# A change to a kernel

A Trainium2 kernel in Tile for eight cores. Each change is traced through the code before it is run; then its result is given, and at the end why.

## The inputs

From the reference program:

~~~python
D_MODEL = 1024
BATCH = 1
SEQ = 256
DEPTH = 1
DEC_BATCH = 1
DEC_SEQ = 1024
PAST_LEN = 128
N_ATTN_HEADS = 8
N_KV_HEADS = 2
ATTN_HEAD_DIM = 64
WINDOW = 128
ATTN_BLOCK = 128
ROPE_THETA = 10000.0
N_GLA_HEADS = 4
GLA_KEY_DIM = 64
GLA_VALUE_DIM = 128
GLA_GATE_RANK = 16
GLA_GATE_NORMALIZER = 16.0
GLA_CHUNK = 64
D_FF = 2816
EPS = 1e-6
ATTN_Q = N_ATTN_HEADS * ATTN_HEAD_DIM
ATTN_KV = N_KV_HEADS * ATTN_HEAD_DIM
GLA_QK = N_GLA_HEADS * GLA_KEY_DIM
GLA_V = N_GLA_HEADS * GLA_VALUE_DIM
MIX_WIDTH = ATTN_Q + GLA_V
IN_SPLIT_OFFSETS = [ATTN_Q, ATTN_Q + ATTN_KV, ATTN_Q + 2 * ATTN_KV, ATTN_Q + 2 * ATTN_KV + GLA_QK, ATTN_Q + 2 * ATTN_KV + 2 * GLA_QK, ATTN_Q + 2 * ATTN_KV + 2 * GLA_QK + GLA_V, ATTN_Q + 2 * ATTN_KV + 2 * GLA_QK + 2 * GLA_V, ATTN_Q + 2 * ATTN_KV + 2 * GLA_QK + 2 * GLA_V + GLA_GATE_RANK]
IN_PROJ_WIDTH = ATTN_Q + 2 * ATTN_KV + 2 * GLA_QK + 2 * GLA_V + 2 * GLA_GATE_RANK
kernel_name = 'hymba_swa_gla_macaron_encoder'
def setup_float32(seed: int = 0) -> dict:
    key = jax.random.key(0)
    ks = jax.random.split(key, 24)
    f32 = jnp.float32
    def w(k, shape, fan_in):
        return jax.random.normal(k, shape, f32) * (fan_in ** -0.5)
    def gain(k, shape):
        return 1.0 + 0.01 * jax.random.normal(k, shape, f32)
    return {
        'x_prompt': jax.random.normal(ks[0], (BATCH, SEQ, D_MODEL), f32),
        'x_sample': jax.random.normal(ks[1], (DEC_BATCH, DEC_SEQ, D_MODEL), f32),
        'norm_ffn1': gain(ks[2], (DEPTH, D_MODEL)),
        'w_ffn1_gate': w(ks[3], (DEPTH, D_MODEL, D_FF), D_MODEL),
        'w_ffn1_up': w(ks[4], (DEPTH, D_MODEL, D_FF), D_MODEL),
        'w_ffn1_down': w(ks[5], (DEPTH, D_FF, D_MODEL), D_FF),
        'norm_mix': gain(ks[6], (DEPTH, D_MODEL)),
        'w_in': w(ks[7], (DEPTH, D_MODEL, IN_PROJ_WIDTH), D_MODEL),
        'attn_sink': 0.5 * jax.random.normal(ks[8], (DEPTH, N_ATTN_HEADS), f32),
        'w_gla_decay_fwd': w(ks[9], (DEPTH, GLA_GATE_RANK, GLA_QK), GLA_GATE_RANK),
        'b_gla_decay_fwd': 0.1 * jax.random.normal(ks[10], (DEPTH, GLA_QK), f32),
        'w_gla_decay_bwd': w(ks[11], (DEPTH, GLA_GATE_RANK, GLA_QK), GLA_GATE_RANK),
        'b_gla_decay_bwd': 0.1 * jax.random.normal(ks[12], (DEPTH, GLA_QK), f32),
        'gla_out_norm': gain(ks[13], (DEPTH, GLA_VALUE_DIM)),
        'w_out': w(ks[14], (DEPTH, MIX_WIDTH, D_MODEL), MIX_WIDTH),
        'norm_ffn2': gain(ks[15], (DEPTH, D_MODEL)),
        'w_ffn2_gate': w(ks[16], (DEPTH, D_MODEL, D_FF), D_MODEL),
        'w_ffn2_up': w(ks[17], (DEPTH, D_MODEL, D_FF), D_MODEL),
        'w_ffn2_down': w(ks[18], (DEPTH, D_FF, D_MODEL), D_FF),
        'norm_final': gain(ks[19], (D_MODEL,)),
    }
def setup_float32(seed=0):
    import zlib
    import numpy as np
    out = dict(_drawn_inputs(seed))
    spreads = {}
    factors = {'norm_ffn1': 8.0,
     'norm_mix': 6.739,
     'attn_sink': 8.0,
     'b_gla_decay_fwd': 4.622,
     'b_gla_decay_bwd': 4.784,
     'gla_out_norm': 8.0,
     'norm_ffn2': 8.0,
     'norm_final': 5.676}
    for name, (base, spread) in spreads.items():
        noise = np.random.default_rng([zlib.crc32(name.encode()), seed]).standard_normal(out[name].shape)
        drawn = base * np.exp(spread * noise) if base else spread * noise
        out[name] = __import__('jax').numpy.asarray(drawn.astype(out[name].dtype))
    for name, factor in factors.items():
        out[name] = (out[name] * factor).astype(out[name].dtype)
    return out
def setup_inputs():
    return {k: jnp.asarray(v).astype(jnp.bfloat16) for k, v in setup_float32(0).items()}
~~~

## The kernel

This version passes the check below. Parts that the changes do not touch are left out, as marked.

~~~python
from contextlib import ExitStack
import numpy as np
import ml_dtypes
from concourse import bass, mybir
from concourse.libnrt import (
    PhysicalAddress,
    get_dma_mask_from_physical,
    logical_to_physical_core_id,
)
BF = mybir.dt.bfloat16
F32 = mybir.dt.float32
I32 = mybir.dt.int32
AF = mybir.ActivationFunctionType
OP = mybir.AluOpType
PE = mybir.EngineType.PE
ACT = mybir.EngineType.Activation
SP = mybir.EngineType.SP
POOL = mybir.EngineType.Pool
NT = 320
ARMS = 128
EPS = 1e-6
SUBS = ((128, 192), (0, 128))
BLK = ((0, 128), (128, 128), (256, 64))
def input_shard_spec():
    tok = (None, ("core_a", "core_b"), None)
    return {
        "x_prompt": tok,
        "x_sample": tok,
# ... lines 29 to 40 left out
def _tables():
# ... lines 42 to 93 left out
    t["idf"] = np.eye(128, dtype=np.float32)
    return t
NWARM = 24
def kernel(tc, ins, outs):
    nc = tc.nc
    V, S, G, T, D = nc.vector, nc.scalar, nc.gpsimd, nc.tensor, nc.sync
    tabs = {k: nc.inline_tensor(a, name="tab_" + k) for k, a in _tables().items()}
    pid = D.partition_id()
    par = pid % 2
    def arm_peer(arm, lg):
        pp = logical_to_physical_core_id(lg, arm.node_id_4, trn_type="TRN2")
        pa = PhysicalAddress.from_phys(pp)
        mask = get_dma_mask_from_physical(arm.pa.phys, pp)
        return dict(pid=pa.pnc, routing_id=pa.rid, dma_engine_mask=mask)
    def incs(arm, src, dst):
        a = logical_to_physical_core_id(src, arm.node_id_4, trn_type="TRN2")
        b = logical_to_physical_core_id(dst, arm.node_id_4, trn_type="TRN2")
        return bin(get_dma_mask_from_physical(a, b)).count("1")
    with ExitStack() as es:
        sb = es.enter_context(tc.sbuf_pool(name="sb", bufs=1))
        wk = es.enter_context(tc.sbuf_pool(name="wk", bufs=2))
        pg = es.enter_context(tc.psum_pool(name="pg", bufs=2))
        pb = es.enter_context(tc.psum_pool(name="pb", bufs=4))
        def bank(name, dt=F32):
            return pb.tile([128, 512 if dt == F32 else 1024], dt, name=name, tag="b")
        def dbank(name):
            return pg.tile([128, 2, 512], F32, name=name, tag="gu")
        ph = [0]
        placed = []
        tags = {}
        def st(shape, dt, name, tag=None, til=None):
            a, b = ph[0], ph[0] if til is None else til
            size = int(np.prod(shape[1:])) * (4 if dt == F32 else 2)
            size = -(-size // 32) * 32
            if tag in tags:
                off = tags[tag]
            else:
                off = 0
                for o, e in sorted((o, e) for o, e, x, y in placed if x <= b and a <= y):
                    if off + size <= o:
                        break
                    off = max(off, e)
                if tag:
                    tags[tag] = off
            placed.append((off, off + size, a, b))
            return sb.tile(shape, dt, name=name, tag=name, offset=off)
        def wt(shape, dt, name, tag):
            return wk.tile(shape, dt, name=name, tag=tag)
        last_mm = [None]
        def keep(t, n):
            for i in range(n):
                T.matmul(t[:, 1, 320:512], lhsT=ones[:], rhs=xm[:, i % 8, 0:192], start=True, stop=True)
        def mm(out, lhsT, rhs, start, stop):
            last_mm[0] = T.matmul(out, lhsT=lhsT, rhs=rhs, start=start, stop=stop)
        def bc(ap, n):
            return ap.unsqueeze(1).to_broadcast([ap.shape[0], n, ap.shape[1]])
        r1 = st([128, 8, NT], BF, "r1", til=9)
        r2 = [st([128, 4, 192], BF, "r2_0", til=9), st([128, 4, 192], BF, "r2_1", til=9), st([128, 8, 128], BF, "r2_2", til=9)]
        r3 = [st([128, 4, 192], BF, f"r3_{i}", til=9) for i in range(2)]
        YP = ((0, 512), (512, 384), (896, 128))
        r3e = [st([128, w], BF, f"r3e_{i}", til=9) for i, (_, w) in enumerate(YP)]
        rk = st([128, 3, NT], BF, "rk", til=9)
        rdc = st([128, 3, 4], F32, "rdc", til=9)
        gr = st([128, 3, 256], BF, "gr", til=9)
        rvt = st([128, 3, 192], BF, "rvt", til=9)
        rv = [rvt[:, j] for j in range(3)]
        fb0 = [st([128, 4, 512], BF, f"fb0{i}", til=9) for i in range(2)]
        fb = [None, st([128, 4, 1024], BF, "fb1", til=9), st([128, 2, 1024], BF, "fb2", til=9)]
        shared = [r1, rk, rdc, gr, rvt, *r2, *r3, *r3e, *fb0, *fb[1:]]
        cc = es.enter_context(
            tc.collective(replica_groups=[list(range(8))], shared_outs=[t[:] for t in shared], sems=24)
        )
        sems = list(cc.sems)
        def pair_sends(pairs):
            js = [(sems.pop(), dst, src) for dst, src in pairs]
            for arm in tc.SwitchCoreId([POOL], n=ARMS):
                peer = dict(
                    pid=arm.pa.pnc ^ 1,
                    routing_id=arm.pa.rid,
                    dma_engine_mask=get_dma_mask_from_physical(arm.pa.phys, arm.pa.phys ^ 1),
                )
                for sem, dst, src in js:
                    cc.remote_dma(dst, src, remote_sem=sem, **peer)
            return [lambda sem=sem, dst=dst: cc.wait_inc(sem, 16, acquire=[dst]) for sem, dst, src in js]
        def pair_send(dst, src):
            return pair_sends([(dst, src)])[0]
        es.enter_context(tc.manual_schedule(engines={PE, ACT, SP, POOL}))
        xs = [st([128, 1024], BF, f"xs{b}") for b in range(2)]
        xp = st([64, 1024], BF, "xp")
        cst = st([128, 1280], BF, "cst", til=9)
        idt = st([128, 128], BF, "idt", til=9)
        ident = idt[:]
        grow1 = st([8, 128], BF, "grow1")
        grow = st([25, 128], BF, "grow")
        def rows8(nm):
            return ins[nm][:].flatten().rearrange("(a b) -> a b", b=128)
        ones = st([128, 128], BF, "ones", til=9)
        V.memset(ones[:], 1.0)
        D.dma_start(out=xs[0][:], in_=ins["x_sample"][0, 0:128, :])
        S.dma_start(out=idt[:], in_=tabs["cst"][:, 0:128])
        G.dma_start(out=grow1[:], in_=rows8("norm_ffn1"))
        D.dma_start(out=xp[:], in_=ins["x_prompt"][0, :, :])
        S.dma_start(out=xs[1][:], in_=ins["x_sample"][0, 128:256, :])
        S.preload_act_table_set("natural_log_exp_and_others")
        FC = ((0, 2), (2, 4), (4, 6), (6, 8), (8, 10), (10, 11))
        def make_gu(i, til):
# ... lines 200 to 209 left out
            def gate(k, f):
                c = [j for j, (a, b) in enumerate(FC) if a <= f < b][0]
                o = (f - FC[c][0]) * 128
                return wg[c][:, k, o : o + 128], wu[c][:, k, o : o + 128]
            return gate, loads
        def make_d(i, til):
            wd = [st([128, 1024], BF, f"w{i}d{k}", til=til) for k in range(11)]
            loads = [(wd[k][:], ins[f"w_ffn{i}_down"][0, k * 128 : k * 128 + 128, :]) for k in range(11)]
            return wd, loads
        gate1, lg1 = make_gu(1, 9)
        wd1, ld1 = make_d(1, 2)
# ... lines 221 to 241 left out
        WK, WKS, WV, WGQ, WGK, WQ, WGG = 32, 160, 288, 608, 736, 864, 1120
# ... lines 243 to 277 left out
        def pump(n):
            for o, i in late[:n]:
                d = D.dma_start(out=o, in_=i)
                tc.add_manual_dep(
                    d.ins,
                    last_mm[0].ins.name,
                    mybir.DependencyInfo(mybir.DependencyClass.Sync, mybir.DependencyReason.DATA),
                    reason="paced weight load",
                )
            del late[:n]
# ... lines 288 to 292 left out
        xq = st([128, 8, NT], BF, "xq", til=1)
        warm = dbank("warm")
        def warmup(n):
            for i in range(n):
                T.matmul(warm[:, i % 2, 0:128], lhsT=ones[:], rhs=ones[:], start=True, stop=True)
        warmup(NWARM)
        tps = [bank("tp", BF) for mi in range(4)]
        tvs = [tp[:, 0 : 2 * NT].rearrange("p (a t) -> p a t", a=2) for tp in tps]
        gps = dbank("gps")
        for src, o, n in ((xs[0], 0, 128), (xp, 256, 64), (xs[1], 128, 128)):
            for m in range(8):
                T.transpose(tvs[m // 2][:, m % 2, o : o + n], src[:, 128 * m : 128 * m + 128], ident[0:n, 0:n])
            if o == 256:
                mm(gps[:, 0, 0:8], grow1[:], ident[0:8, 0:8], True, True)
                V.tensor_copy(out=gain1[:], in_=gps[:, 0, 0:8])
        warmup(6)
        for mi in range(4):
# ... lines 310 to 315 left out
            if mi:
                S.activation(xq[:, m - 1 : m + 1, :], tvs[mi][:], AF.Square)
        for mi in range(4):
            m = 2 * mi
# ... lines 320 to 322 left out
        def rstat(ss, n, name, scale):
            ln = wt([128, NT], F32, "ln", "t1")
            S.activation(ln[:, 0:n], ss, AF.Ln, bias=eps[:], scale=scale)
            r = st([128, n], F32, name, til=ph[0] + (ph[0] == 3))
            S.activation(r[:], ln[:, 0:n], AF.Exp, scale=-0.5)
            return r
        ph[0] = 1
        h1 = st([128, 11, NT], BF, "h1", til=2)
        def gu1(gu, f, w):
            for k in range(8):
                mm(gu[:, w, 0:NT], gate1(k, f)[w], xg[:, k, :], k == 0, k == 7)
        def act1(gu, f):
            tmp = wt([128, 2, NT], BF, "gutmp", "t1")
            V.tensor_tensor(out=tmp[:], in0=gu[:, :, 0:NT], in1=bc(R1[:], 2), op=OP.mult)
            sl = wt([128, NT], BF, "slt", "t2")
            S.activation(sl[:], tmp[:, 0, :], AF.Silu)
            V.tensor_tensor(out=h1[:, f, :], in0=tmp[:, 1, :], in1=sl[:], op=OP.mult)
        g01 = [dbank("gu"), dbank("gu")]
        gu1(g01[0], 0, 0)
        gu1(g01[1], 1, 0)
        ss = bank("ss")
        for k in (0, 1, 2, 3, 4, 5, 6, 7):
            mm(ss[:, 0:NT], ones[:], xq[:, k, :], k == 0, k == 7)
        R1 = rstat(ss[:, 0:NT], NT, "R1", 1.0 / 1024)
        S.preload_act_table_set("silu_and_others")
# ... lines 348 to 351 left out
        for f in range(2, 11):
            gu = dbank("gu")
            gu1(gu, f, 0)
            gu1(gu, f, 1)
            act1(gu, f)
        S.preload_act_table_set("natural_log_exp_and_others")
        ph[0] = 2
# ... lines 359 to 364 left out
        def down1(dn, m, ks):
            for k in ks:
                mm(dn[:, 0:NT], wd1[k][:, 128 * m : 128 * m + 128], h1[:, k, :], k == 0, k == 10)
                if m in (2, 4) and k == 4:
                    pump(2)
        def down1_out(dn, m):
            S.activation(s1[:, m, :], dn[:, 0:NT], AF.Copy, scale=0.5)
            V.scalar_tensor_tensor(
                out=x1[:, m, :], in0=dn[:, 0:NT], scalar=0.5, in1=xT[:, m, :], op0=OP.mult, op1=OP.add
            )
        def recv1(a, b):
            for m in range(a, b):
                V.tensor_tensor(out=x1[:, m, :], in0=x1[:, m, :], in1=r1[:, m, :], op=OP.add)
                if m not in XA:
                    V.tensor_scalar(out=xm[:, m, :], in0=x1[:, m, :], scalar1=gmix[:, m : m + 1], scalar2=None, op0=OP.mult)
        XA = ()
        def sq1(a, b):
            for m in range(a, b):
                if m in XA:
                    S.activation(xm[:, m, :], x1[:, m, :], AF.Copy, scale=gmix[:, m : m + 1])
                S.activation(xmq[:, m, :], x1[:, m, :], AF.Square)
        PIECES = ((0, 2), (2, 4), (4, 6), (6, 7), (7, 8))
        dns = [bank("dn"), bank("dn")]
        for m in range(2):
            down1(dns[m], m, range(10))
# ... lines 390 to 392 left out
        waits = [pair_send(r1[:, 0:2, :], s1[:, 0:2, :])]
        gpb = bank("gpb")
        for pi, (a, b) in enumerate(PIECES[1:], 1):
            for m in range(a, b):
                dn = bank("dn")
                down1(dn, m, range(11))
                down1_out(dn, m)
                if m == 2:
                    mm(gpb[:, 0:25], grow[:], ident[0:25, 0:25], True, True)
                    V.tensor_copy(out=gains[:], in_=gpb[:, 0:25])
            waits.append(pair_send(r1[:, a:b, :], s1[:, a:b, :]))
# ... lines 404 to 420 left out
        ORD = ((2, 1, 0), (0, 1, 2))
        C = st([128, 4, 3], F32, "C")
        diag = st([128, 4, 3, 128], BF, "diag")
        for c in range(4):
            j = ORD[c // 2][0]
            x = 3 * (c // 2) + j
            G.tensor_scalar(out=diag[:, c, j, :], in0=ident, scalar1=gm[:, x : x + 1], scalar2=None, op0=OP.mult)
        pr, ss = bank("pr"), bank("ss2")
        dk = dbank("dk")
        for k in range(8):
            mm(pr[:, 0:NT], win[:, k, 0:128], xm[:, k, :], k == 0, k == 7)
            for j, w in ((0, WK), (1, WKS)):
                mm(dk[:, j, 0:NT], win[:, k, w : w + 128], xm[:, k, :], k == 0, k == 7)
            mm(ss[:, 0:NT], ones[:], xmq[:, k, :], k == 0, k == 7)
        R = rstat(ss[:, 0:NT], NT, "Rm", 1.0 / 1024)
        V.tensor_tensor(out=rT[0:32, :], in0=pr[0:32, 0:NT], in1=R[0:32, :], op=OP.mult)
# ... lines 437 to 442 left out
        def ring(dst, src, half=False):
            sem = sems.pop()
            for arm in tc.SwitchCoreId([POOL], n=ARMS):
                lg = arm.logical
                base, r = lg - lg % 8, lg % 8
                g, p = r // 2, r % 2
                for j in range(3):
                    to = (g + 3 - j) % 4
                    part = (src[:, 0:256] if to > g else src[:, 256:512]) if half else src[:]
                    cc.remote_dma(dst[:, j, :], part, remote_sem=sem, **arm_peer(arm, base + 2 * to + p))
                tot = sum(incs(arm, base + 2 * ((g + j) % 4) + p, lg) for j in (1, 2, 3))
                cc.wait_inc(sem, tot, acquire=[dst[:]])
        ring(rk, kr)
        pump(1)
        nm = st([128, 10], F32, "nm", til=5)
        den = st([128, 10], F32, "den", til=5)
# ... lines 459 to 461 left out
        def kpiece(b, j):
            i = b - 1 + j
            if i < 0:
                return rk[:, 2, 128:256], rv[2][:, 64:128]
            if i > 1:
                return rk[:, 0, 0:128], rv[0][:, 0:64]
            return kr[:, 128 * i : 128 * i + 128], va[:, i, :]
        JO = (0, 2, 1)
        def scores(b, hs):
            us_ = []
            for h in hs:
                e64 = slice(64 * (h % 2), 64 * (h % 2) + 64)
                sp = bank("sp")
                mm(sp[:, 0:256], ident, amask[:, 256 * b : 256 * b + 256], True, False)
                mm(sp[:, 384:385], ident, sinkb[:, h : h + 1], False, False)
                order = [1, 2, 0] if b == 0 else [0, 1, 2]
                for x, j in enumerate(order):
                    mm(
                        sp[:, 128 * JO[j] : 128 * JO[j] + 128], qr[e64, h // 2, 128 * b : 128 * b + 128], kpiece(b, j)[0][e64, :],
                        False, x == 2,
                    )
                us_.append((4 * b + h, sp))
            return us_
        def pscores():
            us_ = []
            for hp in range(2):
                sp = bank("sp")
                mm(sp[:, 64:256], ident, amask[:, 512:704], True, False)
                mm(sp[:, 256:257], ident, sinkb[:, 8 + hp : 9 + hp], False, False)
                for e in range(2):
                    e64 = slice(64 * e, 64 * e + 64)
                    for s in range(4):
                        rhs = kr[e64, 256:320] if s == 0 else rk[e64, s - 1, 256:320]
                        mm(sp[e64, 64 * s : 64 * s + 64], qr[e64, hp, 256:320], rhs, False, s == 3)
                us_.append((8 + hp, sp))
            return us_
        def smax(units, w):
            for u, sp in units:
                V.tensor_reduce(out=nm[:, u : u + 1], in_=sp[:, 0 : w + 1], axis=mybir.AxisListType.X, op=OP.max, negate=True)
        def sexp(units, w):
            ps = []
            for u, sp in units:
                p_ = st([128, 386], BF, f"p_{u}", tag=f"p_{u % 4}{u // 8}", til=5)
                S.activation(p_[:, 0 : w + 1], sp[:, 0 : w + 1], AF.Exp, bias=nm[:, u : u + 1], accum_out=den[:, u : u + 1])
                ps.append((u, p_))
            return ps
        def snorm(ps, eng=V):
            u0, u1 = ps[0][0], ps[-1][0] + 1
            V.reciprocal(rden[:, u0:u1], den[:, u0:u1])
            out = []
            for u, p_ in ps:
                rd = st([128, 128], BF, f"rd_{u}", tag=f"rd_{u % 4}{u // 8}", til=5)
                eng.tensor_scalar(out=rd[:], in0=ident, scalar1=rden[:, u : u + 1], scalar2=None, op0=OP.mult)
                out.append((p_, rd))
            return out
        def probs(b, hs, ps):
            pts = []
            for h, (p_, rd) in zip(hs, ps):
                tp = bank("ptp")
                for j in range(3):
                    mm(tp[:, 128 * j : 128 * j + 128], p_[:, 128 * JO[j] : 128 * JO[j] + 128], rd[:], True, True)
                pt = st([128, 384], BF, f"pt{b}{h}", tag=f"pt{h}", til=5)
                if b == 0 and h % 2:
                    S.copy(out=pt[:], in_=tp[:, 0:384])
                else:
                    V.tensor_copy(out=pt[:], in_=tp[:, 0:384])
                pts.append(pt)
            return pts
        def attend(b, pts, out):
            for h in range(4):
                e, hp = h % 2, h // 2
                for j in range(3):
                    mm(out[64 * e : 64 * e + 64, hp, :], kpiece(b, j)[1], pts[h][:, 128 * j : 128 * j + 128], j == 0, j == 2)
            (V.tensor_copy if b else S.copy)(out=oma[:, :, 128 * b : 128 * b + 128], in_=out)
        def pprobs(ps):
            pts = []
            for hp in range(2):
                p_, rd = ps[hp]
                tp = bank("ptp")
                for s in range(4):
                    mm(tp[0:64, 128 * s : 128 * s + 128], p_[:, 64 * s : 64 * s + 64], rd[:], True, True)
                pt = st([64, 512], BF, f"ptq{hp}")
                if hp == 0:
# ... lines 545 to 547 left out
                pts.append(pt)
            return pts
        def pattend(pts):
            for hp in range(2):
                for e in range(2):
                    for s in range(4):
                        vv = va[0:64, 2, :] if s == 0 else rv[s - 1][0:64, 128:192]
                        mm(
                            oT[64 * e : 64 * e + 64, hp, 256:320], vv, pts[hp][:, 128 * s + 64 * e : 128 * s + 64 * e + 64], s == 0, s == 3
                        )
            V.tensor_copy(out=oma[:, :, 256:320], in_=oT[:, :, 256:320])
        dq = dbank("dq")
        def qproj(j):
            for k in range(8):
                mm(dq[:, j, 0:NT], win[:, k, WQ + 128 * j : WQ + 128 * j + 128], xm[:, k, :], k == 0, k == 7)
        qproj(0)
        pump(1)
        sn = bank("sn")
        for i, (o, n) in enumerate(BLK):
            mm(sn[0:n, i : i + 1], R[0:1, o : o + n], one[0:1, 0:1], True, True)
        z01, z2 = bank("z01"), bank("z2")
        for i, (o, n) in enumerate(BLK):
            dst = z01[:, 256 * i : 256 * i + 256] if i < 2 else z2[0:64, 0:256]
            mm(dst, rT[:, o : o + n], wdec[:], True, True)
        qproj(1)
        pump(1)
        la = st([128, 3, 256], BF, "la")
        zz = ((z01, 0, 128, 512), (z2, 2, 64, 256))
# ... lines 576 to 592 left out
        V.tensor_copy(out=rn[0:64, 2:3], in_=sn[0:64, 2:3])
        dg = dbank("dg")
        for j, w in ((0, WGQ), (1, WGK)):
            for k in range(8):
                mm(dg[:, j, 0:NT], win[:, k, w : w + 128], xm[:, k, :], k == 0, k == 7)
            pump(1)
            if j == 0:
                qp = dbank("qp")
                for jj in range(2):
                    mm(qp[:, jj, 0:NT], cst[:, 128:256], qraw[:, jj, :], True, True)
        qs = wt([128, 2, NT], BF, "qs", "t1")
        V.tensor_tensor(out=qs[:], in0=qp[:, :, 0:NT], in1=bc(csR[:, 1, :], 2), op=OP.mult)
# ... lines 605 to 608 left out
        def vblock(i):
            o, n = BLK[i]
            dvi = bank("dvi")
            for k in range(8):
                mm(dvi[0:n, 0:320], xm[:, k, o : o + n], win[:, k, WV : WV + 320], k == 0, k == 7)
            return dvi
        def vout(i, dvi):
            n = BLK[i][1]
            S.activation(gv[0:n, i, :], dvi[0:n, 64:320], AF.Copy, scale=rn[0:n, i : i + 1])
            V.tensor_scalar(out=va[0:n, i, :], in0=dvi[0:n, 0:64], scalar1=rn[0:n, i : i + 1], scalar2=None, op0=OP.mult)
        cb = dbank("cb")
        for i, (o, n) in enumerate(BLK):
            for d in range(2):
                tri = cst[:, 512 + 128 * d : 640 + 128 * d] if i < 2 else cst[0:64, 768 + 64 * d : 832 + 64 * d]
                ext = cst[:, 896:898] if i < 2 else cst[0:64, 898:900]
                lh = la[0:n, i, 128 * d : 128 * d + 128]
                mm(cb[:, d, o : o + n], lh, tri, True, True)
                mm(cb[:, d, 320 + 2 * i : 322 + 2 * i], lh, ext, True, True)
        sc = st([128, 2, 6], F32, "sc")
        S.activation(sc[:], cb[:, :, 320:326], AF.Exp)
# ... lines 629 to 632 left out
        dv0 = vblock(0)
        pump(1)
        vout(0, dv0)
        dt_ = st([128, 2, 3], F32, "dt")
# ... lines 637 to 658 left out
        vout(1, vblock(1))
        pump(2)
        kn = st([128, 8, 128], BF, "kn")
        ktp = [bank("ktpa"), bank("ktpb")]
        for c in range(8):
            i2, d = (c // 2, c % 2) if c < 6 else (c - 6, c - 6)
            pos = (0, 1, 2, 3, 6, 7, 4, 5)[c]
            o2, n2 = BLK[i2]
            mm(ktp[pos // 4][0:n2, 128 * (pos % 4) : 128 * (pos % 4) + 128], ke[:, d, o2 : o2 + n2], dsc[:, c, :], True, True)
        S.copy(out=kn[:, 0:4, :].rearrange("p a b -> p (a b)"), in_=ktp[0][:])
        V.tensor_copy(out=kn[:, 4:6, :].rearrange("p a b -> p (a b)"), in_=ktp[1][:, 0:256])
# ... lines 670 to 673 left out
        vout(2, vblock(2))
        pump(1)
        sc1 = scores(1, (0, 1))
        smax(sc1, 384)
        gmask = bc(cst[:, 1024:1280], 2)
        am = [st([128, 4, 128], BF, f"am{h}") for h in range(2)]
        aps = dbank("ap")
        for h in range(2):
            for i in range(2):
                for d in range(2):
                    c = (2 * i + d) * 128
                    o = 128 * i
                    mm(
                        aps[:, h, c : c + 128], ke[64 * h : 64 * h + 64, d, o : o + 128], qe[64 * h : 64 * h + 64, d, o : o + 128], True, True
                    )
        us, up = bank("us"), bank("up")
        def ustate(dst, parts):
            for h in range(2):
                for x, (c, i) in enumerate(parts):
                    n = BLK[i][1]
                    mm(
                        dst[64 * h : 64 * h + 64, :], kn[0:n, c, 64 * h : 64 * h + 64],
                        gv[0:n, i, 128 * h : 128 * h + 128], x == 0, x == len(parts) - 1,
                    )
# ... lines 698 to 703 left out
        S.copy(out=gs[:], in_=us[:])
        ring(gr, gs, half=True)
        ring(rvt, va[:].rearrange("p a b -> p (a b)"))
        for h in range(2):
# ... lines 708 to 726 left out
        for c in range(4):
            for x, j in enumerate(ORD[c // 2][1:]):
                V.tensor_scalar(out=diag[:, c, j, :], in0=ident, scalar1=C[:, c, j : j + 1], scalar2=None, op0=OP.mult)
        e1a = sexp(sc1, 384)
        ps1 = snorm(e1a, G)
        dgg = dbank("dgg")
        def ggproj(j):
            for k in range(8):
                mm(dgg[:, j, 0:NT], win[:, k, WGG + 128 * j : WGG + 128 * j + 128], xm[:, k, :], k == 0, k == 7)
        ggproj(0)
        pump(2)
        ggproj(1)
        pump(2)
        sg = st([128, 2, NT], BF, "sg")
        gt = st([128, 2, NT], F32, "gt", tag="gt")
# ... lines 742 to 745 left out
        S.activation(gt[:], sg[:], AF.Exp, scale=-1.0)
        sc1 = scores(1, (2, 3))
        smax(sc1, 384)
        og = dbank("og")
        sin = [bank("sina"), bank("sinb")]
        for c in range(4):
            for j in range(3):
                dst = sin[c % 2][:, 128 * (c // 2) : 128 * (c // 2) + 128]
                mm(dst, diag[:, c, j, :], gr[:, j, 128 * (c % 2) : 128 * (c % 2) + 128], j == 0, j == 2)
        SS = {}
        for d in range(2):
            for i in range(3):
                SS[d, i] = st([128, 128], BF, f"SS{d}{i}")
                src = sin[i == 2][:, 128 * d : 128 * d + 128]
                sc_ = sc[:, d, 2 * i + d : 2 * i + d + 1]
                if i == 1 - d:
                    V.scalar_tensor_tensor(out=SS[d, i][:], in0=src, scalar=kd[:, d : d + 1], in1=Us[:, d, :], op0=OP.mult, op1=OP.add)
                elif i == 2:
                    S.activation(SS[d, i][:], src, AF.Copy, scale=sc_)
                else:
                    V.tensor_scalar(out=SS[d, i][:], in0=src, scalar1=sc_, scalar2=None, op0=OP.mult)
        app = dgg[0:64, :, 320:448]
        for h in range(2):
            h64 = slice(64 * h, 64 * h + 64)
            for d in range(2):
                mm(app[:, h, 64 * d : 64 * d + 64], ke[h64, d, 256:320], qe[h64, d, 256:320], True, True)
        pump(1)
        for d in range(2):
            V.tensor_tensor(
                out=amp[0:64].rearrange("p (h d) c -> p h d c", d=2)[:, :, d, :],
                in0=app[:, :, 64 * d : 64 * d + 64],
                in1=bc(cst[0:64, 1024 + 128 * d : 1088 + 128 * d], 2),
                op=OP.mult,
            )
        e1b = sexp(sc1, 384)
        ps1 += snorm(e1b, G)
        S.activation(gt[:], gt[:], AF.Ln, bias=1.0)
        for h in range(2):
            for i, (o, n) in enumerate(BLK[:2]):
                for d in range(2):
                    mm(og[:, h, o : o + n], gv[:, i, 128 * h : 128 * h + 128], am[h][:, 2 * i + d, :], i + d == 0, False)
        for h in range(2):
            h64 = slice(64 * h, 64 * h + 64)
            for i, (o, n) in enumerate(BLK):
                for d in range(2):
                    mm(og[:, h, o : o + n], SS[d, i][h64, :], qe[h64, d, o : o + n], False, False)
        for h in range(2):
            for d in range(2):
                mm(og[:, h, 256:320], gv[:, 2, 128 * h : 128 * h + 128], amp[:, 2 * h + d, :], False, d == 1)
        pump(3)
        osq = st([128, 2, NT], BF, "osq")
        gt2 = st([128, 2, NT], BF, "gt2")
        S.activation(osq[:], og[:, :, 0:NT], AF.Square)
        S.activation(gtb[:], gt[:], AF.Exp, scale=-1.0)
        V.tensor_tensor(out=sg[:], in0=ggr[:], in1=gtb[:], op=OP.mult)
        V.scalar_tensor_tensor(out=gt2[:], in0=og[:, :, 0:NT], scalar=ggla, in1=sg[:], op0=OP.mult, op1=OP.mult)
        pt1 = probs(1, (0, 1), ps1[0:2])
        psc = pscores()
        pump(2)
        smax(psc, 256)
        pt1 += probs(1, (2, 3), ps1[2:4])
        epa = sexp(psc, 256)
        psp = snorm(epa)
        gln = st([128, 2, NT], BF, "gln", tag="gtb")
        glt = st([128, 2, NT], F32, "glt", tag="gt")
        gss = dbank("gss")
        for h in range(2):
            mm(gss[:, h, 0:NT], ones[:], osq[:, h, :], True, True)
        S.activation(glt[:], gss[:, :, 0:NT], AF.Ln, bias=eps[:], scale=1.0 / 128)
        S.activation(gln[:], glt[:], AF.Exp, scale=-0.5)
        V.tensor_tensor(out=omg[:], in0=gt2[:], in1=gln[:], op=OP.mult)
        oT = dbank("oT")
        attend(1, pt1, oT[:, :, 128:256])
        pump(6)
        ph[0] = 4
        wd2, ld2 = make_d(2, 9)
        late.extend(ld2)
        late.append((gfin[:], ins["norm_final"][:].partition_broadcast(128)))
        x2, xf, xfq = [], [], []
        for si, (o, n) in enumerate(SUBS):
            x2.append(x1[:, :, o : o + n])
            xf.append(st([128, 8, n], BF, f"xf_{si}", til=9))
            xfq.append(st([128, 8, n], BF, f"xfq_{si}", til=9))
        s2 = [st([128, 8, n], BF, f"s2_{i}") for i, (_, n) in enumerate(SUBS)]
        xb2 = st([128, 8, 128], BF, "xb2", til=9)
        omix = [oma[:, 0], oma[:, 1], omg[:, 0], omg[:, 1]]
        def oproj(si, items, kss=((2, 3), (0, 1))):
            o, n = SUBS[si]
            for ks in kss:
                for bank_ap, ms in items:
                    for x, m in enumerate(ms):
                        for k in ks:
                            mm(
                                bank_ap[:, x * n : x * n + n], wout[:, k, 128 * m : 128 * m + 128], omix[k][:, o : o + n],
                                x == 0 and k == 2, k == 1 and x == len(ms) - 1,
                            )
            return [(ms, b_[:, 0 : len(ms) * n].rearrange("p (m t) -> p m t", t=n)) for b_, ms in items]
        def oev(si, part):
            ms, ov = part
            sl_ = slice(ms[0], ms[-1] + 1)
            S.copy(out=s2[si][:, sl_, :], in_=ov)
        def oadd(si, part):
            ms, ov = part
            sl_ = slice(ms[0], ms[-1] + 1)
            V.tensor_tensor(out=x2[si][:, sl_, :], in0=ov, in1=x2[si][:, sl_, :], op=OP.add)
        def orecv(si, parts, r):
            base = parts[0][0][0]
            for ms, ov in parts:
                sl_ = slice(ms[0], ms[-1] + 1)
                V.tensor_tensor(out=x2[si][:, sl_, :], in0=x2[si][:, sl_, :], in1=r[:, ms[0] - base : ms[-1] + 1 - base, :], op=OP.add)
                for m in ms:
                    if m % 2 == 0:
                        V.tensor_scalar(out=xf[si][:, m, :], in0=x2[si][:, m, :], scalar1=gffn2[:, m : m + 1], scalar2=None, op0=OP.mult)
                    else:
                        S.activation(xf[si][:, m, :], x2[si][:, m, :], AF.Copy, scale=gffn2[:, m : m + 1])
        ppt = pprobs(psp)
        da = dbank("opa")
        ia = [(da[:, 0, :], (0, 1)), (da[:, 1, :], (2, 3))]
        oproj(0, ia, ((2, 3),))
        pattend(ppt)
        ib = [(bank("op_"), (4, 5)), (bank("op_"), (6, 7))]
        oproj(0, ib, ((2, 3),))
        pa_ = oproj(0, ia, ((0, 1),))
        for p_ in pa_:
            oev(0, p_)
        wa = pair_send(r2[0][:], s2[0][:, 0:4, :])
        pb_ = oproj(0, ib, ((0, 1),))
        for p_ in pb_:
            oev(0, p_)
        wb = pair_send(r2[1][:], s2[0][:, 4:8, :])
        for p_ in pa_:
            oadd(0, p_)
        for p_ in pb_:
            oadd(0, p_)
        sc0 = scores(0, (0, 1))
        smax(sc0, 384)
        e0a = sexp(sc0, 384)
        sc0 = scores(0, (2, 3))
        smax(sc0, 384)
        e0a += sexp(sc0, 384)
        wa()
        orecv(0, pa_, r2[0])
        wb()
        orecv(0, pb_, r2[1])
        ps0 = snorm(e0a)
        ph[0] = 5
        h2 = [st([128, 11, n], BF, f"h2_{si}") for si, (_, n) in enumerate(SUBS)]
        R2 = [None, None]
        def stat2(si):
            n = SUBS[si][1]
            for m0 in range(0, 8, 4):
                S.activation(xfq[si][:, m0 : m0 + 4, :], x2[si][:, m0 : m0 + 4, :], AF.Square)
            ss = bank("ss3")
            for k in range(8):
                mm(ss[:, 0:n], ones[:], xfq[si][:, k, :], k == 0, k == 7)
            if si == 0:
                R2[si] = rstat(ss[:, 0:n], n, f"R2_{si}", 1.0 / 1024)
            else:
                nv_, na, r = (st([128, n], F32, f"q{c}") for c in range(3))
                ni = st([128, n], I32, "qi")
                V.tensor_scalar(out=nv_[:], in0=ss[:, 0:n], scalar1=1.0 / 1024, scalar2=EPS, op0=OP.mult, op1=OP.add)
                V.tensor_scalar(out=ni[:], in0=nv_[:].bitcast(I32), scalar1=1, scalar2=None, op0=OP.arith_shift_right)
                V.tensor_scalar(out=ni[:], in0=ni[:], scalar1=-1, scalar2=0x5F3759DF, op0=OP.mult, op1=OP.add)
                cur = ni[:].bitcast(F32)
                for it in range(3):
                    V.tensor_tensor(out=na[:], in0=cur, in1=cur, op=OP.mult)
                    V.scalar_tensor_tensor(out=na[:], in0=nv_[:], scalar=-0.5, in1=na[:], op0=OP.mult, op1=OP.mult)
                    V.scalar_tensor_tensor(out=r[:], in0=na[:], scalar=1.5, in1=cur, op0=OP.add, op1=OP.mult)
                    cur = r[:]
                R2[si] = r
        def gu2(si, f0, nf):
            n = SUBS[si][1]
            gu = dbank("gu2")
            for w in range(2):
                for f in range(f0, f0 + nf):
                    for k in range(8):
                        mm(gu[:, w, (f - f0) * n : (f - f0) * n + n], gate2(k, f)[w], xf[si][:, k, :], k == 0, k == 7)
            return gu
        def gu2_halves(si, f0, nf):
            n = SUBS[si][1]
            gu = dbank("gu2")
            for k0 in (0, 4):
                for w in range(2):
                    for f in range(f0, f0 + nf):
                        for k in range(k0, k0 + 4):
                            mm(
                                gu[:, w, (f - f0) * n : (f - f0) * n + n], gate2(k, f)[w], xf[si][:, k, :],
                                k == 0 and f == f0, k == 7 and f == f0 + nf - 1,
                            )
            return gu
        def act2(si, f0, nf, gu):
            n = SUBS[si][1]
            tmp = wt([128, 2, 512], BF, "gutmp2", "t1")
            V.tensor_tensor(
                out=tmp[:, :, 0 : nf * n].rearrange("p w (f t) -> p w f t", t=n),
                in0=gu[:, :, 0 : nf * n].rearrange("p w (f t) -> p w f t", t=n),
                in1=R2[si][:].unsqueeze(1).unsqueeze(1).to_broadcast([128, 2, nf, n]),
                op=OP.mult,
            )
            sl = wt([128, 512], BF, "slt2", "t2")
            S.activation(sl[:, 0 : nf * n], tmp[:, 0, 0 : nf * n], AF.Silu)
            V.tensor_tensor(
                out=h2[si][:, f0 : f0 + nf, :].rearrange("p f t -> p (f t)"), in0=tmp[:, 1, 0 : nf * n], in1=sl[:, 0 : nf * n], op=OP.mult
            )
        tiles0 = [(f, min(2, 11 - f)) for f in range(0, 11, 2)]
        g0 = gu2_halves(0, *tiles0[0])
        pump(len(late) - 12)
        stat2(0)
        pt0 = probs(0, (0, 1, 2, 3), ps0)
        attend(0, pt0, bank("oT0")[:, 0:256].rearrange("p (a t) -> p a t", a=2))
        pc_ = oproj(1, [(bank("op_"), (0, 1, 2, 3)), (bank("op_"), (4, 5, 6, 7))])
        for p_ in pc_:
            oev(1, p_)
        wc = pair_send(r2[2][:], s2[1][:])
        for p_ in pc_:
            oadd(1, p_)
        g1 = gu2(0, *tiles0[1])
        pump(4)
        S.preload_act_table_set("silu_and_others")
        act2(0, *tiles0[0], g0)
        act2(0, *tiles0[1], g1)
        act2(0, *tiles0[2], gu2(0, *tiles0[2]))
        pump(2)
        wc()
        orecv(1, pc_, r2[2])
        V.tensor_copy(out=xb2[:], in_=x2[1])
        act2(0, *tiles0[3], gu2(0, *tiles0[3]))
        pump(2)
        stat2(1)
        for t in tiles0[4:]:
            act2(0, *t, gu2(0, *t))
            pump(2)
        act2(1, 0, 2, gu2(1, 0, 2))
        s3 = [st([128, 8, 192], BF, "s3_0"), st([128, 1024], BF, "s3_1")]
        y0 = st([128, 8, 192], BF, "y0")
        y0q = st([128, 8, 192], BF, "y0q")
        def yrecv(m0):
            waits[5 + m0 // 4]()
            V.tensor_tensor(out=y0[:, m0 : m0 + 4, :], in0=x2[0][:, m0 : m0 + 4, :], in1=r3[m0 // 4][:], op=OP.add)
            S.activation(y0q[:, m0 : m0 + 4, :], y0[:, m0 : m0 + 4, :], AF.Square)
        for m0 in range(0, 8, 4):
            for ma in (m0, m0 + 2):
                dn = bank("dn2")
                dnv = dn[:, 0:384].rearrange("p (m t) -> p m t", t=192)
                for m in (ma, ma + 1):
                    for k in range(11):
                        mm(dnv[:, m - ma, :], wd2[k][:, 128 * m : 128 * m + 128], h2[0][:, k, :], k == 0, k == 10)
                S.activation(s3[0][:, ma : ma + 2, :], dnv, AF.Copy, scale=0.5)
                V.scalar_tensor_tensor(
                    out=x2[0][:, ma : ma + 2, :], in0=dnv, scalar=0.5, in1=x2[0][:, ma : ma + 2, :], op0=OP.mult, op1=OP.add
                )
                if ma == 4:
                    yrecv(0)
            waits.append(pair_send(r3[m0 // 4][:], s3[0][:, m0 : m0 + 4, :]))
        g1 = gu2(1, 2, 3)
        yrecv(4)
        ssn = st([128, 8], F32, "ssn")
        V.memset(ssn[:], 1.0)
        rr = st([128, 4], F32, "rr")
        sqj = st([128, 512], BF, "sqj")
        ssy = bank("ssy")
        yts = []
        OB = ((1, 0, 128), (2, 128, 64))
        for i, o, n in OB:
            yt = bank("yt", BF)
            for m in range(8):
                T.transpose(yt[0:n, 128 * m : 128 * m + 128], y0[:, m, o : o + n], ident)
            yts.append(yt)
            if i == 1:
                for i_, o_, n_ in OB:
                    for m in range(8):
                        mm(ssy[0:n_, i_ : i_ + 1], y0q[:, m, o_ : o_ + n_], ones[:, 0:1], m == 0, m == 7)
        col = {}
        for i, o, n in OB:
            col[i] = [st([128, 1], F32, f"n{c}{i}") for c in range(3)], st([128, 1], I32, f"ni{i}")
        for i, o, n in OB:
# ... lines 1022 to 1050 left out
        for (i, o, n), yt in zip(OB, yts):
# ... lines 1052 to 1055 left out
            else:
# ... lines 1057 to 1062 left out
                ])])
        act2(1, 2, 3, g1)
        act2(1, 5, 4, gu2(1, 5, 4))
        act2(1, 9, 2, gu2(1, 9, 2))
        S.preload_act_table_set("natural_log_exp_and_others")
        y1 = st([128, 1024], BF, "y1")
# ... lines 1069 to 1071 left out
        for i, (c0, w) in enumerate(YP):
            ye = bank("ye")
            yes.append(ye)
            for k in range(11):
# ... lines 1076 to 1082 left out
        for i, (c0, w) in enumerate(YP):
            waits[7 + i]()
            cs = slice(c0, c0 + w)
            V.scalar_tensor_tensor(out=y1[:, cs], in0=yes[i][:, 0:w], scalar=0.5, in1=r3e[i][:], op0=OP.mult, op1=OP.add)
            S.activation(sqj[:, 0:w], y1[:, cs], AF.Square, accum_out=ssn[:, i : i + 1])
            if i == 1:
                V.tensor_tensor(out=bsum[:], in0=ssn[:, 0:1], in1=ssn[:, 1:2], op=OP.add)
# ... lines 1090 to 1098 left out
~~~

## The check

Each version is built for the chip and then run in the instruction-level simulator with its race detector on. The run must end, and the outputs must be finite and agree with the reference within bounds. A version can fail by a data race, a semaphore race, a deadlock, NaN or inf, wrong values, a read of memory that it has not written, or a refusal by the build. The simulator fills memory that was never written with NaN and refuses most reads of bytes that still belong to an earlier tile. Tile gives a tile its slot at its first write; tiles of one tag take their slots in the order in which the code first writes them, while other ready work may be reordered; a deadlock over slots is found when the kernel is built.

## Change 1, to the kernel above

~~~diff
--- before.py
+++ after.py
@@ -143,6 +143,9 @@
         def keep(t, n):
             for i in range(n):
                 T.matmul(t[:, 1, 320:512], lhsT=ones[:], rhs=xm[:, i % 8, 0:192], start=True, stop=True)
+        def keep2(t, n):
+            for i in range(n):
+                T.matmul(t[:, 1, 384:512], lhsT=ones[:], rhs=ones[:], start=True, stop=True)
         def mm(out, lhsT, rhs, start, stop):
             last_mm[0] = T.matmul(out, lhsT=lhsT, rhs=rhs, start=start, stop=stop)
         def bc(ap, n):
@@ -792,7 +795,7 @@
         for h in range(2):
             for d in range(2):
                 mm(og[:, h, 256:320], gv[:, 2, 128 * h : 128 * h + 128], amp[:, 2 * h + d, :], False, d == 1)
-        pump(3)
+        pump(5)
         osq = st([128, 2, NT], BF, "osq")
         gt2 = st([128, 2, NT], BF, "gt2")
         S.activation(osq[:], og[:, :, 0:NT], AF.Square)
@@ -801,7 +804,7 @@
         V.scalar_tensor_tensor(out=gt2[:], in0=og[:, :, 0:NT], scalar=ggla, in1=sg[:], op0=OP.mult, op1=OP.mult)
         pt1 = probs(1, (0, 1), ps1[0:2])
         psc = pscores()
-        pump(2)
+        pump(3)
         smax(psc, 256)
         pt1 += probs(1, (2, 3), ps1[2:4])
         epa = sexp(psc, 256)
@@ -816,7 +819,7 @@
         V.tensor_tensor(out=omg[:], in0=gt2[:], in1=gln[:], op=OP.mult)
         oT = dbank("oT")
         attend(1, pt1, oT[:, :, 128:256])
-        pump(6)
+        pump(3)
         ph[0] = 4
         wd2, ld2 = make_d(2, 9)
         late.extend(ld2)
@@ -863,38 +866,36 @@
         ia = [(da[:, 0, :], (0, 1)), (da[:, 1, :], (2, 3))]
         oproj(0, ia, ((2, 3),))
         pattend(ppt)
-        ib = [(bank("op_"), (4, 5)), (bank("op_"), (6, 7))]
-        oproj(0, ib, ((2, 3),))
         pa_ = oproj(0, ia, ((0, 1),))
         for p_ in pa_:
             oev(0, p_)
         wa = pair_send(r2[0][:], s2[0][:, 0:4, :])
-        pb_ = oproj(0, ib, ((0, 1),))
+        pb_ = oproj(0, [(bank("op_"), (4, 5)), (bank("op_"), (6, 7))])
         for p_ in pb_:
             oev(0, p_)
         wb = pair_send(r2[1][:], s2[0][:, 4:8, :])
         for p_ in pa_:
             oadd(0, p_)
+        sc0 = scores(0, (0, 1))
+        g0 = dbank("gu2")
+        keep2(g0, 10)
+        wa()
+        orecv(0, pa_, r2[0])
         for p_ in pb_:
             oadd(0, p_)
-        sc0 = scores(0, (0, 1))
-        smax(sc0, 384)
-        e0a = sexp(sc0, 384)
-        sc0 = scores(0, (2, 3))
-        smax(sc0, 384)
-        e0a += sexp(sc0, 384)
-        wa()
-        orecv(0, pa_, r2[0])
+        sc0 += scores(0, (2, 3))
+        keep2(g0, 10)
         wb()
         orecv(0, pb_, r2[1])
-        ps0 = snorm(e0a)
+        smax(sc0, 384)
         ph[0] = 5
         h2 = [st([128, 11, n], BF, f"h2_{si}") for si, (_, n) in enumerate(SUBS)]
         R2 = [None, None]
+        def squares2(si):
+            for m0 in range(0, 8, 4):
+                S.activation(xfq[si][:, m0 : m0 + 4, :], x2[si][:, m0 : m0 + 4, :], AF.Square)
         def stat2(si):
             n = SUBS[si][1]
-            for m0 in range(0, 8, 4):
-                S.activation(xfq[si][:, m0 : m0 + 4, :], x2[si][:, m0 : m0 + 4, :], AF.Square)
             ss = bank("ss3")
             for k in range(8):
                 mm(ss[:, 0:n], ones[:], xfq[si][:, k, :], k == 0, k == 7)
@@ -921,9 +922,8 @@
                     for k in range(8):
                         mm(gu[:, w, (f - f0) * n : (f - f0) * n + n], gate2(k, f)[w], xf[si][:, k, :], k == 0, k == 7)
             return gu
-        def gu2_halves(si, f0, nf):
+        def gu2_halves(gu, si, f0, nf):
             n = SUBS[si][1]
-            gu = dbank("gu2")
             for k0 in (0, 4):
                 for w in range(2):
                     for f in range(f0, f0 + nf):
@@ -932,7 +932,6 @@
                                 gu[:, w, (f - f0) * n : (f - f0) * n + n], gate2(k, f)[w], xf[si][:, k, :],
                                 k == 0 and f == f0, k == 7 and f == f0 + nf - 1,
                             )
-            return gu
         def act2(si, f0, nf, gu):
             n = SUBS[si][1]
             tmp = wt([128, 2, 512], BF, "gutmp2", "t1")
@@ -948,9 +947,14 @@
                 out=h2[si][:, f0 : f0 + nf, :].rearrange("p f t -> p (f t)"), in0=tmp[:, 1, 0 : nf * n], in1=sl[:, 0 : nf * n], op=OP.mult
             )
         tiles0 = [(f, min(2, 11 - f)) for f in range(0, 11, 2)]
-        g0 = gu2_halves(0, *tiles0[0])
+        gu2_halves(g0, 0, *tiles0[0])
         pump(len(late) - 12)
+        squares2(0)
         stat2(0)
+        e0a = sexp(sc0, 384)
+        ps0 = snorm(e0a)
+        g1 = gu2(0, *tiles0[1])
+        pump(4)
         pt0 = probs(0, (0, 1, 2, 3), ps0)
         attend(0, pt0, bank("oT0")[:, 0:256].rearrange("p (a t) -> p a t", a=2))
         pc_ = oproj(1, [(bank("op_"), (0, 1, 2, 3)), (bank("op_"), (4, 5, 6, 7))])
@@ -959,8 +963,6 @@
         wc = pair_send(r2[2][:], s2[1][:])
         for p_ in pc_:
             oadd(1, p_)
-        g1 = gu2(0, *tiles0[1])
-        pump(4)
         S.preload_act_table_set("silu_and_others")
         act2(0, *tiles0[0], g0)
         act2(0, *tiles0[1], g1)
@@ -968,13 +970,15 @@
         pump(2)
         wc()
         orecv(1, pc_, r2[2])
+        squares2(1)
         V.tensor_copy(out=xb2[:], in_=x2[1])
         act2(0, *tiles0[3], gu2(0, *tiles0[3]))
         pump(2)
+        act2(0, *tiles0[4], gu2(0, *tiles0[4]))
+        pump(2)
         stat2(1)
-        for t in tiles0[4:]:
-            act2(0, *t, gu2(0, *t))
-            pump(2)
+        act2(0, *tiles0[5], gu2(0, *tiles0[5]))
+        pump(2)
         act2(1, 0, 2, gu2(1, 0, 2))
         s3 = [st([128, 8, 192], BF, "s3_0"), st([128, 1024], BF, "s3_1")]
         y0 = st([128, 8, 192], BF, "y0")
~~~

### Trace

1. The diff, hunk by hunk.
 - `keep2` is added: `ones` by `ones` into `t[:, 1, 384:512]`, a PSUM write of 128 columns.
 - `pump` counts move from 3, 2, 6 to 5, 3, 3. They touch only the `late` list of weight loads.
 - `ib` is dropped. The two `op_` banks (tag "b") are now filled by one `oproj` with the default `kss`, after `wa` is sent.
 - `scores(0, (0, 1))` comes first, then `g0 = dbank("gu2")` (tag "gu"), `keep2(g0, 10)`, `wa()`, `orecv(0, pa_, ...)`, `oadd` of `pb_`, `sc0 += scores(0, (2, 3))`, a second `keep2`, `wb()`, `orecv(0, pb_, ...)`, and one `smax(sc0, 384)` over four units.
 - `sexp` and `snorm` leave this place.
 - `squares2` is split out of `stat2`.
 - `gu2_halves` takes `gu` as an argument and returns nothing.
 - After `gu2_halves(g0, ...)` come `pump`, `squares2(0)`, `stat2(0)`, then `e0a = sexp(sc0, 384)`, `ps0 = snorm(e0a)`, and `g1` with its `pump(4)`, all before `probs`.
 - `g1` leaves its later place. `squares2(1)` follows the second `orecv`. `stat2(1)` moves after the `tiles0[4]` pair, and the loop is unrolled.

2. The pump counts. The first three sum to 11 before and after (3+2+6, 5+3+3). The later `pump(len(late) - 12)` therefore sees the same list length, and each load carries its own dependency on `last_mm[0]`. A load moved earlier waits on an earlier `mm`, and its destination tile is still ordered by its readers. The weights loaded are the same ones in the same order, so this closes.

3. Does `keep2` spoil `g0`? The columns it writes are 384 to 511 of bank half 1. `gu2_halves` with `n` = 192 and `nf` = 2 writes columns 0 to 383 of both halves. For `w` = 1 its first matmul has `k == 0 and f == f0`, so start is true. The Trainium skill's PSUM page says that such a matmul clears the written bits of the whole 2 KiB bank. The second `f` then finds clear bits and overwrites. `keep2` ends before that on the same PE queue, and `act2` reads only `0 : nf * n`, which is 384. `ones` is [128, 128] BF, written once at the top. The values are safe.

4. Tag "gu" has `bufs=2`. The order of first writes is `gss`, `oT`, `da`, `g0`, `g1`, then the `gu2` of `tiles0[2]`. `g0` takes the slot of `oT`, whose last access is the `V.tensor_copy` in `pattend`; that sits earlier and needs nothing later. `g1` takes the slot of `da`, whose last access is `oadd(0, p_)` over `pa_`, also earlier. (`orecv` unpacks `ov` but does not read it.) The tile of `tiles0[2]` takes the slot of `g0` after `act2(0, *tiles0[0], g0)`. No wait points forward in code order on this tag.

5. The remote waits. `wa` and `wb` keep their semaphores; the sends stay in the order `wa`, `wb`, `wc`. Each send depends on `oproj` and `oev` only, none of which waits for a peer inside this stretch. Both cores of a pair therefore reach their sends before any wait, and no cycle across cores follows.

6. Tag "b" has `bufs=4`: `pb = es.enter_context(tc.psum_pool(name="pb", bufs=4))`. First writes in the changed code:
 - `op_` (4,5): slot p.
 - `op_` (6,7): slot q.
 - `sp` of head 0: slot r.
 - `sp` of head 1: slot s.
 - `sp` of head 2: needs the release of an `op_` tile, given by `oadd(0, p_)` over `pb_`, which now stands before `sc0 += scores(0, (2, 3))`. That `oadd` may queue behind `orecv(0, pa_, ...)` and so behind `wa()`, which is met as in step 5.
 - `sp` of head 3: the other `op_` slot, likewise.
 Here all four slots hold `sp` tiles of `sc0`. The earlier `ptp` and `psc` tiles have all had their last readers.

7. When is an `sp` tile of `sc0` released? Its readers are `smax`, by `V.tensor_reduce(... in_=sp[:, 0 : w + 1] ...)`, and `sexp`, by `S.activation(p_[:, 0 : w + 1], sp[:, 0 : w + 1], AF.Exp, ...)`. A release depends on all accessors, so no slot comes free before the first activation of `e0a = sexp(sc0, 384)`.

8. Which tile of tag "b" is written next? `gu2_halves` writes `g0` only. `pump` is DMA and `squares2(0)` writes SBUF. Then `stat2(0)` has `ss = bank("ss3")` and `mm(ss[:, 0:n], ones[:], xfq[si][:, k, :], k == 0, k == 7)`. This is the fifth live tile of a tag with four slots, so its first matmul must wait for `sexp` of one head.

9. Can `sexp` run before that matmul? Its inputs `sp` and `nm` are ready. The queue must be examined, however. `stat2(0)` takes the branch `si == 0` and calls `rstat(ss[:, 0:n], ...)`, whose first instruction is `S.activation(ln[:, 0:n], ss, AF.Ln, ...)`, followed by an Exp, both on ACT. The code has `tc.manual_schedule(engines={PE, ACT, SP, POOL})`, so ACT runs in the order written: `squares2(0)`, Ln, Exp, then `sexp`. The skill's ScalarE queue is strict FIFO as well. Ln waits for the `ss3` matmuls, these wait for a slot, the slot waits for the `sexp` activation, and that one stands behind Ln on ACT. The cycle is closed.

10. Does anything break it? The former code ran `e0a = sexp(sc0, 384)` for two heads, then `e0a += sexp(sc0, 384)` for the other two, all before `stat2(0)`, so all four slots were returning by then. In the changed code the only statements between the last `scores` and `stat2(0)` that touch `sc0` are the `smax` reductions, which do not finish the tiles' use. PE is manual too, so nothing on that queue steps past `ss3` in a way that would help, and nothing later than `sexp` could free a slot sooner.

11. The remaining places. `squares2(1)` stands after `orecv(1, pc_, ...)`, so `x2[1]` is complete; `stat2(1)` reads `xfq[1]` later and takes the V branch, and by then its bank has no such holder. `R2[1]` is first read in `act2(1, 0, 2, ...)`, after `stat2(1)`. `ph[0]` is 5 when the `p_` and `rd_` tiles of block 0 are first placed, against 4 before; their tags already fix the offsets and carry `til=5`, so the offsets do not move. The matmul in `oproj` for `ib` keeps the same start and stop conditions. None of these fails by itself.

12. Weighing. The one fault is the slot cycle of steps 6 to 9. It depends on no timing, since four live `sp` banks meet a fifth tile whose reader stands ahead of the releasing reader on an in-order engine. Such a cycle is found when the kernel is built, ahead of any value or race check. The forecast is a deadlock over the slots of tag "b" at `ss3`.

Verdict before the run: it deadlocks (chance of passing: 4 in 100).

### Result

The version deadlocked.

~~~text
concourse.bass_interp.DeadlockException: Deadlock detected!
Tile ss3_4396 (needed by I-4397, InstMatmult from kernel.py::150) is waiting for a slot of tag 'b' of pool 'pb' (bufs=4); all of that tag's slots are held by sp_4292, sp_4298, sp_4324, sp_4330.
If the tiles on a line above must be live at the same time, raise bufs= for their tag or give some of them another tag.
Core 0, ins I-4398, InstMatmult from kernel.py::150 deadlocked waiting for instruction I-4397, InstMatmult from kernel.py::150 to start in instruction I-4398
Core 0, ins I-4399, InstMatmult from kernel.py::150 deadlocked waiting for instruction I-4398, InstMatmult from kernel.py::150 to start in instruction I-4399
Core 0, ins I-4406, InstActivation from kernel.py::328 deadlocked waiting for instruction I-4404, InstMatmult from kernel.py::150 to complete in instruction I-4406
Core 0, ins I-4408, InstActivation from kernel.py::330 deadlocked waiting for instruction I-4406, InstActivation from kernel.py::328 to complete in instruction I-4408
Core 0, ins I-4410, InstActivation from kernel.py::508 deadlocked waiting for instruction I-4408, InstActivation 
~~~

## Trying a fix

Steps 6 to 9 of the trace found this fault: the waiting tile `ss3_4396` is step 8's `bank("ss3")`, the holders `sp_4292`, `sp_4298`, `sp_4324` and `sp_4330` are the four tiles of step 6, and activations I-4406, I-4408 and I-4410 are Ln, Exp and the first `sexp`. The message is cut there.

~~~diff
--- before.py
+++ after.py
@@ -951,6 +951,6 @@
         pump(len(late) - 12)
         squares2(0)
+        e0a = sexp(sc0, 384)
         stat2(0)
-        e0a = sexp(sc0, 384)
         ps0 = snorm(e0a)
         g1 = gu2(0, *tiles0[1])
~~~

The four `sexp` activations now stand ahead of Ln on ACT and need only the scores and `smax`, so they free all four `sp` slots without waiting for `ss3`. The four `ptp` tiles follow, and the fourth needs only the Ln read of `ss3`. Offsets of `p_` stay fixed by their tags. What remains at risk is `pump(4)` before `probs`, and the left-out lifetimes of tiles read after it. Chance of passing: 85 in 100.

The patched version passed the check.

The run confirms that the cycle is gone and no second fault showed; the patched version was not run on a chip. The patch cures the fault. It gives up having Ln and Exp of `stat2(0)` ahead of the four block 0 exponentials on ACT. "need only the scores and `smax`" is false: their `p_` tiles reuse offsets that `probs(1, ...)` reads. The lifetimes of left-out tiles were a guess; the pass bears them out.

## Why change 1 failed

The rule comes from the code and the message: a slot of tag "b" comes free only after all readers of its tile, and `pb` has `bufs=4`. When those readers stand on ACT, which `manual_schedule` keeps in the written order, they must be written ahead of any ACT reader of a tile that needs their slot. Before the change all four `sexp` activations preceded `stat2(0)`, so `ss3` waited for nothing behind its own Ln.

On a chip. The build stops while the instructions are being ordered, so no program exists and nothing reaches a chip.

The trace in hindsight. The forecast was right, and steps 6 to 9 decided it.

Step 1 has one false count: "`squares2(1)` follows the second `orecv`". It follows `orecv(1, pc_, r2[2])`, the third call, after the two with `si` 0. Nothing rests on it.

Step 5 also goes too far when it says that both cores reach their sends before any wait. That holds for `wa` and `wb` only. `wc` is sent after `wa()` and `wb()`, and its `oproj` stands on PE behind `gu2_halves`, which reads the `xf[0]` that `orecv(0, ...)` writes. No cycle across cores follows all the same, because the peer's `wa` and `wb` sends wait for no remote count from this stretch.

The pumps of step 2 sum to 11 both ways, and in step 3 `gu2_halves` writes columns 0 to 383 beside the 384 to 511 of `keep2`. That `keep2`, the "gu" slots, the sends and the moved pumps do no harm is supported by the patched version, which keeps those lines and passed. No deciding step rested on left-out lines.

To carry over. When a change moves the last readers of tiles later, count the live tiles of their tag at each first write in between. Where the slots run out, check whether the releasing reader stands, on an engine kept in written order, behind an instruction that waits for the new tile.
